# A change to a kernel

A Trainium2 kernel in Tile for eight cores. Each change is traced through the code before it is run; then its result is given, and at the end why.

## The inputs

From the reference program:

~~~python
D_MODEL = 2048
BATCH = 1
SEQ = 256
DEPTH = 1
ATTN_HEADS = 8
ATTN_HEAD_DIM = 128
MOBA_BLOCK = 256
MOBA_TOPK = 3
MOBA_Q_CHUNK = 64
REL_BUCKETS = 32
REL_MAX_DIST = 128
RET_HEADS = 8
RET_KEY_DIM = 128
RET_VAL_DIM = 256
RET_CHUNK = 128
ROPE_BASE = 10000.0
FFN_DIM = 5632
CONV_WIDTH = 3
EPS = 1e-6
ATTN_WIDTH = ATTN_HEADS * ATTN_HEAD_DIM
RET_QK_WIDTH = RET_HEADS * RET_KEY_DIM
RET_V_WIDTH = RET_HEADS * RET_VAL_DIM
IN_SPLITS = (ATTN_WIDTH, ATTN_WIDTH, ATTN_WIDTH, RET_QK_WIDTH, RET_QK_WIDTH,
             RET_V_WIDTH, RET_V_WIDTH, D_MODEL, D_MODEL)
IN_WIDTH = sum(IN_SPLITS)
N_MOD = 6
kernel_name = "hybrid_moba_retention_block"
_drawn_inputs = setup_float32
def setup_float32(seed: int = 0) -> dict:
    key = jax.random.key(0)
    ks = jax.random.split(key, 18)
    f32 = jnp.float32
    L = DEPTH
    def nrm(k, shape, scale):
        return jax.random.normal(k, shape, f32) * scale
    return {
        "x": nrm(ks[0], (BATCH, SEQ, D_MODEL), 1.0),
        "c": nrm(ks[1], (BATCH, D_MODEL), 1.0),
        "w_ada": nrm(ks[2], (L, D_MODEL, N_MOD * D_MODEL), D_MODEL ** -0.5),
        "b_ada": nrm(ks[3], (L, N_MOD * D_MODEL), 0.01),
        "norm1_g": 1.0 + nrm(ks[4], (L, D_MODEL), 0.02),
        "w_in": nrm(ks[5], (L, D_MODEL, IN_WIDTH), D_MODEL ** -0.5),
        "q_norm_g": 1.0 + nrm(ks[6], (L, ATTN_HEAD_DIM), 0.02),
        "k_norm_g": 1.0 + nrm(ks[7], (L, ATTN_HEAD_DIM), 0.02),
        "rel_bias": nrm(ks[8], (REL_BUCKETS, ATTN_HEADS), 0.3),
        "ret_norm_g": 1.0 + nrm(ks[9], (L, RET_V_WIDTH), 0.02),
        "w_attn_br": nrm(ks[10], (L, ATTN_WIDTH, D_MODEL), ATTN_WIDTH ** -0.5),
        "w_ret_br": nrm(ks[11], (L, RET_V_WIDTH, D_MODEL), RET_V_WIDTH ** -0.5),
        "w_o": nrm(ks[12], (L, D_MODEL, D_MODEL), D_MODEL ** -0.5),
        "norm2_g": 1.0 + nrm(ks[13], (L, D_MODEL), 0.02),
        "w_up": nrm(ks[14], (L, D_MODEL, 2 * FFN_DIM), D_MODEL ** -0.5),
        "conv_w": nrm(ks[15], (L, CONV_WIDTH, 2 * FFN_DIM), CONV_WIDTH ** -0.5),
        "conv_b": nrm(ks[16], (L, 2 * FFN_DIM), 0.01),
        "w_down": nrm(ks[17], (L, FFN_DIM, D_MODEL), FFN_DIM ** -0.5),
    }
def setup_float32(seed=0):
    import zlib
    import numpy as np
    out = dict(_drawn_inputs(seed))
    spreads = {}
    factors = {'b_ada': 3.424,
     'norm1_g': 5.321,
     'q_norm_g': 8.0,
     'k_norm_g': 8.0,
     'rel_bias': 10.779,
     'ret_norm_g': 8.0,
     'norm2_g': 14.28,
     'conv_b': 33.289}
    for name, (base, spread) in spreads.items():
        noise = np.random.default_rng([zlib.crc32(name.encode()), seed]).standard_normal(out[name].shape)
        drawn = base * np.exp(spread * noise) if base else spread * noise
        out[name] = __import__('jax').numpy.asarray(drawn.astype(out[name].dtype))
    for name, factor in factors.items():
        out[name] = (out[name] * factor).astype(out[name].dtype)
    return out
def setup_inputs():
    return {k: jnp.asarray(v).astype(jnp.bfloat16) for k, v in setup_float32(0).items()}
~~~

## The kernel

This version passes the check below.

~~~python
import math
import numpy as np
import ml_dtypes
import concourse.bass as bass
from concourse import mybir
BF = mybir.dt.bfloat16
F32 = mybir.dt.float32
ALU = mybir.AluOpType
ACT = mybir.ActivationFunctionType
AX = mybir.AxisListType
D = 2048
S = 256
KT = D // 128
FFN = 5632
FC = FFN // 8
EPS = 1e-6
GROUPS = [list(range(8))]
ALL8 = ("core_a", "core_b", "hbm")
def input_shard_spec():
    return {
        "x": (None, None, ALL8),
        "norm1_g": (None, ALL8),
        "norm2_g": (None, ALL8),
        "ret_norm_g": (None, ALL8),
        "rel_bias": (None, ALL8),
        "w_attn_br": (None, None, ALL8),
        "w_ret_br": (None, None, ALL8),
        "w_o": (None, None, ALL8),
        "w_down": (None, ALL8, None),
    }
def _bucket(n):
    n = np.maximum(np.asarray(n), 0)
    nf = np.maximum(n, 1).astype(np.float32)
    large = 16 + (np.log(nf / np.float32(16)) / np.float32(math.log(8.0)) * np.float32(16)).astype(np.int32)
    return np.where(n < 16, n, np.minimum(large, 31))
def _tables():
    onehot = np.zeros((33, 383), np.float32)
    for m in range(383):
        d = 255 - m
        if d >= 0:
            onehot[_bucket(d), m] = 1.0
        else:
            onehot[32, m] = 1.0
    half = 64
    freqs = np.power(np.float32(10000.0), -np.arange(half, dtype=np.float32) / half)
    ang = np.arange(S, dtype=np.float32)[None, :] * freqs[:, None]
    cos = np.concatenate([np.cos(ang), np.cos(ang)], 0)
    sin = np.concatenate([np.sin(ang), -np.sin(ang)], 0)
    rope = np.stack([cos, sin], 1)
    dec = np.zeros((8, 128, 256), np.float64)
    p = np.arange(128)[:, None]
    c = np.arange(256)[None, :]
    for h in range(8):
        g = 1.0 - 2.0 ** (-5.0 - h)
        dec[h] = np.where(c >= p, g ** np.maximum(c - p, 0), 0.0) * 128.0**-0.5
    eye = np.stack([np.eye(128), np.eye(128)[::-1]], 1)
    b = ml_dtypes.bfloat16
    return (onehot.astype(b), rope.astype(b), dec.astype(np.float32), eye.astype(b))
def kernel(tc, ins, outs):
    nc = tc.nc
    out = outs[0]
    onehot_np, rope_np, dec_np, eye_np = _tables()
    onehot_d = nc.inline_tensor(onehot_np, "onehot_tab")
    rope_d = nc.inline_tensor(rope_np, "rope_tab")
    dec_d = nc.inline_tensor(dec_np, "dec_tab")
    eye_d = nc.inline_tensor(eye_np, "eye_tab")
    ext_d = nc.dram_tensor("bias_ext", [1, 384], BF)
    V, A, T, G, SP = nc.vector, nc.scalar, nc.tensor, nc.gpsimd, nc.sync
    DI = mybir.DependencyInfo(mybir.DependencyClass.Sync, mybir.DependencyReason.DATA)
    pid = SP.partition_id()
    import contextlib
    with contextlib.ExitStack() as es:
        cst = es.enter_context(tc.sbuf_pool(name="cst", bufs=1))
        wp = es.enter_context(tc.sbuf_pool(name="wp", bufs=1))
        sb = es.enter_context(tc.sbuf_pool(name="sb", bufs=1))
        pa = es.enter_context(tc.psum_pool(name="pa", bufs=1))
        ssa = sb.tile([128, 8, 2], F32, name="ssa")
        hT8 = sb.tile([128, 2, 8, 256], BF, name="hT8")
        eva = sb.tile([128, 8, 256], BF, name="eva")
        evr = sb.tile([128, 8, 512], BF, name="evr")
        ev3s = [sb.tile([128, 8, 256], BF, name=f"ev3_{h}") for h in range(2)]
        ev4 = sb.tile([128, 2, 8, 260], BF, name="ev4")
        evs2 = sb.tile([128, 8, 2], BF, name="evs2")
        cc = es.enter_context(tc.collective(
            replica_groups=GROUPS, shared_outs=[t[:] for t in (ssa, hT8, eva, evr, *ev3s, ev4, evs2)], sems=18))
        free_sems = list(cc.sems)
        es.enter_context(tc.manual_schedule())
        def psum(tag, dt=F32):
            bufs = {"acc": 5, "tr": 2, "mv": 1}[tag]
            return pa.tile([128, 2048 // (2 if dt == BF else 4)], dt, tag=tag, bufs=bufs, name=tag)
        def xchg(dst, src, **kw):
            sem = free_sems.pop(0)
            cc.remote_dma_broadcast_einops(dst, src, remote_sem=sem, **kw)
            cc.wait_inc(sem, 16, acquire=[dst])
        chain = []
        def wload1(dst, src, depth=3):
            d = SP.dma_start(out=dst, in_=src)
            if len(chain) >= depth:
                tc.add_manual_dep(d.ins, chain[-depth].ins.name, DI, reason="bounded queue")
            chain.append(d)
            return d
        def wload(dst, src, parts=2, depth=3, gate=None):
            n = dst.shape[1]
            for a in range(0, n, n // parts):
                d = wload1(dst[:, a:a + n // parts, :], src[:, a:a + n // parts, :], depth)
                if gate is not None:
                    tc.add_manual_dep(d.ins, gate.ins.name, DI, reason="exchange first")
                    gate = None
        w8 = lambda name, shape=(KT, 256): wp.tile([128, *shape], BF, tag="w8", bufs=8, name=name)
        kview = lambda ap: ap.rearrange("(k p) n -> p k n", p=128)
        win = ins["w_in"]
        wup = ins["w_up"]
        ada = {}
        def adaload(sec, **kw):
            ada[sec] = w8(f"ada{sec}")
            wload(ada[sec][:], kview(ins["w_ada"][0, :, bass.ds(pid * 256 + sec * 2048, 256)]), **kw)
        def winload(dst, col, n, **kw):
            wload(dst, kview(win[0, :, bass.ds(pid * n + col, n)]), **kw)
        rowsC = cst.tile([16, 128], BF, name="rowsC")
        rowsP = cst.tile([20, 128], BF, name="rowsP")
        rowsB = cst.tile([44, 128], BF, name="rowsB")
        xs = sb.tile([128, 2, 256], BF, name="xs")
        A.dma_start(out=xs[:], in_=ins["x"].rearrange("o (h p) n -> p (o h) n", p=128))
        eye = cst.tile([128, 2, 128], BF, name="eye")
        G.dma_start(out=eye[:], in_=eye_d[:, :, :])
        ident = eye[:, 0, :]
        anti = eye[:, 1, :]
        A.dma_start(out=rowsC[:], in_=ins["c"].rearrange("o (r p) -> (o r) p", p=128))
        mhalf = cst.tile([128, 4], F32, name="mhalf")
        V.memset(mhalf[:], -0.5)
        warm = cst.tile([128, 2], F32, name="warm")
        A.activation(warm[:], mhalf[:, 0:2], ACT.Tanh)
        for a, n, nm in ((12, 2, "norm1_g"), (14, 2, "norm2_g"), (16, 2, "ret_norm_g"), (18, 1, "q_norm_g"),
                         (19, 1, "k_norm_g")):
            A.dma_start(out=rowsP[a:a + n, :], in_=ins[nm].rearrange("o (r p) -> (o r) p", p=128))
        adaload(1)
        SP.dma_start(out=rowsP[0:12, :],
                     in_=ins["b_ada"].rearrange("o (s n) -> (o s) n", s=6)[:, bass.ds(pid * 256, 256)]
                     .rearrange("s (j p) -> s j p", p=128))
        adaload(0)
        relc = cst.tile([33, 1], BF, name="relc")
        V.memset(relc[32:33, :], -1.0e30)
        onehot = cst.tile([33, 383], BF, name="onehot")
        rope = cst.tile([128, 2, 256], BF, name="rope")
        dec = cst.tile([128, 256], F32, name="dec")
        acts = [sb.tile([128, 256], BF, name=f"act{i}") for i in range(6)]
        V.memset(acts[5][64:128, :], 0.0)
        onesb = cst.tile([128, 1], BF, name="onesb")
        V.memset(onesb[:], 1.0)
        onesf = cst.tile([128, 128], F32, name="onesf")
        V.memset(onesf[:], 1.0)
        ss0 = sb.tile([128, 2], F32, name="ss0")
        junk = sb.tile([128, 256], BF, name="junk")
        for h in range(2):
            V.scalar_tensor_tensor(junk[:], xs[:, h, :], 1.0, xs[:, h, :], ALU.mult, ALU.mult,
                                   accum_out=ss0[:, h:h + 1])
        xchg(ssa[:], ss0[:], repeat="R p f -> S p R f")
        G.dma_start(out=relc[0:32, :], in_=ins["rel_bias"][:, :])
        G.dma_start(out=onehot[:], in_=onehot_d[:, :])
        wsec = {}
        def secload(nm, col, **kw):
            wsec[nm] = w8("w" + nm)
            winload(wsec[nm][:], col, 256, **kw)
        secload("vr", 5120)
        pt = psum("tr", BF)
        T.transpose(pt[:, 0:16], rowsC[:], ident[0:16, 0:16])
        colC = cst.tile([128, 16], F32, name="colC")
        V.tensor_copy(colC[:], pt[:, 0:16])
        th = sb.tile([128, 16], F32, name="th")
        A.activation(th[:], colC[:], ACT.Tanh, scale=0.5)
        pid_a = A.partition_id()
        cw = ins["conv_w"][0]
        for base, nt, src in ((0, 3, cw), (33, 1, ins["conv_b"])):
            for half in range(2):
                b0 = base + half * 5 * nt
                A.dma_start(out=rowsB[b0:b0 + 5 * nt, :],
                             in_=src[:, bass.ds(pid_a * FC + half * FFN, 640)].rearrange("o (r p) -> o r p", p=128))
                A.dma_start(out=rowsB[base + 10 * nt:base + 11 * nt, half * 64:half * 64 + 64],
                             in_=src[:, bass.ds(pid_a * FC + half * FFN + 640, 64)])
        pxr = psum("tr", BF)
        for h in range(2):
            for j in range(2):
                T.transpose(pxr[:, j * 256 + h * 128:j * 256 + h * 128 + 128], xs[:, h, j * 128:(j + 1) * 128], ident)
        xT = sb.tile([128, 2, 256], BF, name="xT")
        V.tensor_copy(xT[:].rearrange("p a b -> p (a b)"), pxr[:, 0:512])
        sc = sb.tile([128, 16], F32, name="sc")
        V.scalar_tensor_tensor(sc[:], th[:], 1.0, colC[:], ALU.add, ALU.mult)
        csil = sb.tile([128, 16], BF, name="csil")
        V.tensor_scalar(csil[:], sc[:], 0.5, None, ALU.mult)
        mod = sb.tile([128, 6, 2], F32, name="mod")
        def modmm(sec):
            pm = psum("mv")
            for kk in range(0, KT, 8):
                for j in range(2):
                    for k in range(kk, kk + 8):
                        T.matmul(pm[:, j:j + 1], lhsT=ada[sec][:, k, j * 128:(j + 1) * 128], rhs=csil[:, k:k + 1],
                                 start=k == 0 and j == 0, stop=k == KT - 1 and j == 1)
            return pm
        def modadd(sec, pm):
            V.tensor_tensor(mod[:, sec, :], pm[:, 0:2], b_adac[:, sec, :], ALU.add)
        rs1 = sb.tile([128, 2], F32, name="rs1")
        V.tensor_reduce(rs1[:], ssa[:].rearrange("p r h -> p h r"), op=ALU.add, axis=AX.X)
        V.tensor_scalar(rs1[:], rs1[:], 1.0 / D, EPS, ALU.mult, ALU.add)
        rstd1 = sb.tile([128, 2], F32, name="rstd1")
        G.tensor_tensor(rstd1[:], rs1[:], mhalf[:, 0:2], ALU.pow)
        xn = sb.tile([128, 2, 256], BF, tag="xn", bufs=1, name="xn")
        for h in range(2):
            V.tensor_scalar(xn[:, h, :], xs[:, h, :], rstd1[:, h:h + 1], None, ALU.mult)
        pm1 = modmm(1)
        pt2 = psum("tr", BF)
        T.transpose(pt2[:, 0:20], rowsP[:], ident[0:20, 0:20])
        colA = cst.tile([128, 20], F32, name="colA")
        V.tensor_copy(colA[:], pt2[:, 0:20])
        b_adac = colA[:, 0:12].rearrange("p (s j) -> p s j", j=2)
        g1c, g2c, grc = colA[:, 12:14], colA[:, 14:16], colA[:, 16:18]
        modadd(1, pm1)
        A1 = sb.tile([128, 2], F32, name="A1")
        V.scalar_tensor_tensor(A1[:], mod[:, 1, :], 1.0, g1c, ALU.add, ALU.mult)
        pxn = psum("tr", BF)
        for h in range(2):
            for j in range(2):
                T.transpose(pxn[:, j * 256 + h * 128:j * 256 + h * 128 + 128], xn[:, h, j * 128:(j + 1) * 128], ident)
        pm0 = modmm(0)
        modadd(0, pm0)
        hown = sb.tile([128, 2, 256], BF, name="hown")
        for j in range(2):
            ho = V.tensor_scalar(hown[:, j, :], pxn[:, j * 256:(j + 1) * 256], A1[:, j:j + 1], mod[:, 0, j:j + 1],
                                 ALU.mult, ALU.add)
            xchg(hT8[:, j], hown[:, j, :], repeat="R p f -> S p R f")
        def warm_pe(n):
            pw = psum("mv")
            for _ in range(n):
                T.matmul(pw[:, 0:256], lhsT=ident, rhs=xT[:, 0, :], start=True, stop=True)
        warm_pe(20)
        hT = [hT8[:, k % 2, k // 2, :] for k in range(KT)]
        KO = list(range(0, KT, 2)) + list(range(1, KT, 2))
        pe = psum("mv")
        T.matmul(pe[0:1, 0:383], lhsT=relc[:], rhs=onehot[:], start=True, stop=True)
        extr = sb.tile([1, 384], BF, name="extr")
        V.tensor_copy(extr[:, 0:383], pe[0:1, 0:383])
        G.dma_start(out=rope[:], in_=rope_d[:, :, :])
        G.dma_start(out=ext_d[:, 0:383], in_=extr[:, 0:383])
        biasT = cst.tile([128, 256], BF, name="biasT")
        G.dma_start(out=biasT[:], in_=bass.AP(ext_d, 0, [[1, 128], [1, 256]]))
        wqk2 = w8("wqk2")
        for i in range(2):
            winload(wqk2[:, :, i * 128:(i + 1) * 128], 3072 + 1024 * i, 128, gate=ho if i == 0 else None)
        SP.dma_start(out=dec[:], in_=dec_d[bass.ds(pid, 1), :, :].rearrange("o p c -> p (o c)"))
        secload("gr", 7168, parts=4)
        wqk = w8("wqk")
        for i in range(2):
            winload(wqk[:, :, i * 128:(i + 1) * 128], 1024 * i, 128)
        wv = wp.tile([128, KT, 128], BF, name="wv")
        winload(wv[:], 2048, 128)
        secload("ga", 9216, parts=4)
        secload("gb", 11264, parts=4)
        watt = wp.tile([128, 8, 256], BF, name="watt")
        wload(watt[:], kview(ins["w_attn_br"][0]), parts=2)
        wret = w8("wret")
        wload(wret[:], kview(ins["w_ret_br"][0]), parts=4)
        wo = w8("wo")
        wload(wo[:], kview(ins["w_o"][0]), parts=4, depth=4)
        adaload(2, parts=4, depth=4)
        adaload(4, parts=4, depth=4)
        up0 = []
        for half in range(2):
            t = w8(f"up0{half}")
            wload(t[:], kview(wup[0, :, bass.ds(pid * FC + half * FFN, 256)]), parts=4, depth=4)
            up0.append(t)
        up1 = wp.tile([128, KT, 2, 448], BF, name="up1")
        for half in range(2):
            for a in range(0, KT, 2):
                wload1(up1[:, a:a + 2, half, :], kview(wup[0, :, bass.ds(pid * FC + half * FFN + 256, 448)])[:, a:a + 2, :],
                       depth=4)
            if half == 0:
                adaload(3, parts=4, depth=4)
        wd = []
        for kt in range(0, 6, 2):
            t = w8(f"wd{kt}", (2, D))
            for i in range(2):
                rows = 128 if kt + i < 5 else 64
                wload1(t[0:rows, i, :], ins["w_down"][0, (kt + i) * 128:(kt + i) * 128 + rows, :])
                wd.append(t[:, i, :])
        adaload(5)
        pv = psum("acc")
        for h in range(2):
            for ks in (KO[:8], KO[8:]):
                for k in ks:
                    T.matmul(pv[:, h * 256:(h + 1) * 256], lhsT=hT[k][:, h * 128:(h + 1) * 128],
                             rhs=wsec["vr"][:, k, :], start=k == 0, stop=k == KT - 1)
        vR = sb.tile([128, 512], BF, name="vR")
        A.copy(vR[:], pv[:, :])
        pr = [psum("acc"), psum("acc")]
        qkr = sb.tile([128, 2, 256], BF, name="qkr")
        def rotate(qk):
            src = pr[qk][:, 0:256]
            t1 = sb.tile([128, 256], F32, tag="t1", bufs=1, name="t1")
            t2 = sb.tile([128, 256], F32, tag="t2", bufs=1, name="t2")
            V.tensor_tensor(t1[:], src, rope[:, 0, :], ALU.mult)
            V.tensor_tensor(t2[0:64, :], src[64:128, :], rope[64:128, 1, :], ALU.mult)
            V.tensor_tensor(t2[64:128, :], src[0:64, :], rope[0:64, 1, :], ALU.mult)
            V.tensor_tensor(qkr[:, qk, :], t1[:], t2[:], ALU.add)
        for qk in range(2):
            for k in range(KT):
                T.matmul(pr[qk][:, 0:256], lhsT=wqk2[:, k, qk * 128:(qk + 1) * 128], rhs=hT[k],
                         start=k == 0, stop=k == KT - 1)
            rotate(qk)
        tg = sb.tile([128, 512], BF, name="tg")
        sg = sb.tile([128, 512], BF, name="sg")
        grh = sb.tile([128, 2], F32, name="grh")
        V.tensor_scalar(grh[:], grc, 0.5, None, ALU.mult)
        def gr_mm(j):
            pg = psum("acc")
            for k in range(KT):
                T.matmul(pg[:, 0:256], lhsT=wsec["gr"][:, k, j * 128:(j + 1) * 128], rhs=hT[k],
                         start=k == 0, stop=k == KT - 1)
            A.activation(tg[:, j * 256:j * 256 + 256], pg[:, 0:256], ACT.Tanh, scale=0.5)
            return pg
        def gr_silu(j, pg):
            V.scalar_tensor_tensor(sg[:, j * 256:j * 256 + 256], tg[:, j * 256:j * 256 + 256], 1.0, pg[:, 0:256],
                                   ALU.add, ALU.mult)
        pg0 = gr_mm(0)
        pz = psum("acc")
        T.matmul(pz[:, 0:256], lhsT=qkr[:, 1, 0:128], rhs=qkr[:, 0, :], start=True, stop=True)
        T.matmul(pz[:, 256:384], lhsT=qkr[:, 1, 128:256], rhs=qkr[:, 0, 128:256], start=True, stop=True)
        sd = sb.tile([128, 384], BF, name="sd")
        V.tensor_tensor(sd[:, 0:256], pz[:, 0:256], dec[:], ALU.mult)
        V.tensor_tensor(sd[:, 256:384], pz[:, 256:384], dec[:, 0:128], ALU.mult)
        pg1 = gr_mm(1)
        py = psum("acc")
        T.matmul(py[:, 0:256], lhsT=sd[:, 0:128], rhs=vR[:, 0:256], start=True, stop=True)
        T.matmul(py[:, 256:512], lhsT=sd[:, 128:256], rhs=vR[:, 0:256], start=True, stop=False)
        T.matmul(py[:, 256:512], lhsT=sd[:, 256:384], rhs=vR[:, 256:512], start=False, stop=True)
        gr_silu(0, pg0)
        st = sb.tile([128, 2, 6], F32, name="st")
        mv = sb.tile([128, 2, 2], F32, name="mv_")
        for h in range(2):
            V.bn_stats(st[:, h, :], py[:, h * 256:(h + 1) * 256])
            V.bn_aggr(mv[:, h, :], st[:, h, :])
        ve = sb.tile([128, 2], F32, name="ve")
        V.tensor_scalar(ve[:], mv[:, :, 1], EPS, None, ALU.add)
        rsr = sb.tile([128, 2], F32, name="rsr")
        G.tensor_tensor(rsr[:], ve[:], mhalf[:, 0:2], ALU.pow)
        gr_silu(1, pg1)
        zr = sb.tile([128, 2, 256], BF, tag="xn", bufs=1, name="zr")
        for h in range(2):
            V.tensor_scalar(zr[:, h, :], py[:, h * 256:(h + 1) * 256], mv[:, h, 0:1], rsr[:, h:h + 1],
                            ALU.subtract, ALU.mult)
        pqk = [psum("acc"), psum("acc")]
        ss = sb.tile([128, 4], F32, name="ss")
        for h in range(2):
            for k in range(KT):
                T.matmul(pqk[h][:, 0:256], lhsT=hT[k][:, h * 128:(h + 1) * 128], rhs=wqk[:, k, :],
                         start=k == 0, stop=k == KT - 1)
            for qk in range(2):
                A.activation(junk[:, 0:128], pqk[h][:, qk * 128:qk * 128 + 128], ACT.Square,
                             accum_out=ss[:, h * 2 + qk:h * 2 + qk + 1])
            if h == 0:
                pzt = psum("tr", BF)
                for j in range(2):
                    for hh in range(2):
                        T.transpose(pzt[:, j * 256 + hh * 128:j * 256 + hh * 128 + 128],
                                    zr[:, hh, j * 128:(j + 1) * 128], ident)
                myr = sb.tile([128, 2, 256], BF, name="myr")
                for j in range(2):
                    V.scalar_tensor_tensor(myr[:, j, :], pzt[:, j * 256:j * 256 + 256], grh[:, j:j + 1],
                                           sg[:, j * 256:j * 256 + 256], ALU.mult, ALU.mult)
                xchg(evr[:], myr[:].rearrange("p a b -> p (a b)"), repeat="R p f -> S p R f")
        ssm = sb.tile([128, 4], F32, name="ssm")
        V.tensor_scalar(ssm[:], ss[:], 1.0 / 128, EPS, ALU.mult, ALU.add)
        rqk = sb.tile([128, 4], F32, name="rqk")
        G.tensor_tensor(rqk[:], ssm[:], mhalf[:], ALU.pow)
        qkn = sb.tile([128, 2, 2, 128], BF, name="qkn")
        for h in range(2):
            for qk in range(2):
                V.tensor_scalar(qkn[:, qk, h, :], pqk[h][:, qk * 128:qk * 128 + 128],
                                rqk[:, h * 2 + qk:h * 2 + qk + 1], None, ALU.mult)
        pva = psum("acc")
        for h in range(2):
            for k in range(KT):
                T.matmul(pva[:, h * 128:(h + 1) * 128], lhsT=hT[k][:, h * 128:(h + 1) * 128], rhs=wv[:, k, :],
                         start=k == 0, stop=k == KT - 1)
        vA = sb.tile([128, 2, 128], BF, name="vA")
        A.copy(vA[:].rearrange("p a b -> p (a b)"), pva[:, 0:256])
        pq = psum("tr", BF)
        for i in range(2):
            for h in range(2):
                T.transpose(pq[:, i * 256 + h * 128:i * 256 + h * 128 + 128], qkn[:, i, h, :], ident)
        qT = sb.tile([128, 256], BF, name="qT")
        kTt = sb.tile([128, 256], BF, name="kTt")
        V.tensor_scalar(qT[:], pq[:, 0:256], colA[:, 18:19], None, ALU.mult)
        V.tensor_scalar(kTt[:], pq[:, 256:512], colA[:, 19:20], 128.0**-0.5, ALU.mult, ALU.mult)
        def gate_mm(nm, ks, p, **kw):
            for k in ks:
                for j in range(2):
                    T.matmul(p[:, j * 256:(j + 1) * 256], lhsT=wsec[nm][:, k, j * 128:(j + 1) * 128],
                             rhs=hT[k], start=k == 0 and j == 0, stop=k == KT - 1 and j == 1)
        def gate_tanh(nm, p):
            t = sb.tile([128, 2, 256], BF, name="t" + nm)
            A.activation(t[:].rearrange("p a b -> p (a b)"), p[:], ACT.Tanh, scale=0.5)
            return t
        pga = psum("acc")
        gate_mm("ga", range(0, 4), pga)
        ps = psum("acc")
        s0, s1 = ps[:, 0:128], ps[:, 128:384]
        T.matmul(s0, lhsT=qT[:, 0:128], rhs=kTt[:, 0:128], start=True, stop=False)
        T.matmul(s0, lhsT=anti, rhs=biasT[:, 128:256], start=False, stop=True)
        T.matmul(s1, lhsT=qT[:, 128:256], rhs=kTt[:, :], start=True, stop=False)
        T.matmul(s1, lhsT=anti, rhs=biasT[:, 0:256], start=False, stop=True)
        nmx = sb.tile([128, 2], F32, name="nmx")
        sm = sb.tile([128, 2], F32, name="sm")
        pe_ = sb.tile([128, 384], F32, name="pexp")
        pn = sb.tile([128, 384], BF, name="pn")
        rsm = sb.tile([128, 2], F32, name="rsm")
        for h, (a, b) in enumerate(((0, 128), (128, 384))):
            V.tensor_reduce(nmx[:, h:h + 1], ps[:, a:b], op=ALU.max, axis=AX.X, negate=True)
            A.activation(pe_[:, a:b], ps[:, a:b], ACT.Exp, bias=nmx[:, h:h + 1], accum_out=sm[:, h:h + 1])
        V.reciprocal(rsm[:], sm[:])
        for h, (a, b) in enumerate(((0, 128), (128, 384))):
            V.tensor_scalar(pn[:, a:b], pe_[:, a:b], rsm[:, h:h + 1], None, ALU.mult)
        gate_mm("ga", range(4, 12), pga)
        pp = psum("tr", BF)
        for i in range(3):
            T.transpose(pp[:, i * 128:(i + 1) * 128], pn[:, i * 128:(i + 1) * 128], ident)
        pT = sb.tile([128, 384], BF, name="pT")
        V.tensor_copy(pT[:], pp[:, 0:384])
        gate_mm("ga", range(12, 16), pga)
        tga = gate_tanh("ga", pga)
        po = psum("acc")
        T.matmul(po[:, 0:128], lhsT=vA[:, 0, :], rhs=pT[:, 0:128], start=True, stop=True)
        T.matmul(po[:, 128:256], lhsT=vA[:, 0, :], rhs=pT[:, 128:256], start=True, stop=False)
        T.matmul(po[:, 128:256], lhsT=vA[:, 1, :], rhs=pT[:, 256:384], start=False, stop=True)
        mya = sb.tile([128, 256], BF, name="mya")
        V.tensor_copy(mya[:], po[:, 0:256])
        xchg(eva[:], mya[:], repeat="R p f -> S p R f")
        pgb = psum("acc")
        gate_mm("gb", range(16), pgb)
        tgb = gate_tanh("gb", pgb)
        A.activation(warm[:], mhalf[:, 0:2], ACT.Silu)
        x1T = sb.tile([128, 2, 256], F32, name="x1T")
        x1b = sb.tile([128, 2, 256], BF, name="x1b")
        pba = psum("acc")
        for j in range(2):
            for r in range(8):
                T.matmul(pba[:, j * 256:(j + 1) * 256], lhsT=watt[:, r, j * 128:(j + 1) * 128], rhs=eva[:, r, :],
                         start=r == 0, stop=r == 7)
        u1 = sb.tile([128, 2, 256], F32, name="u1")
        V.scalar_tensor_tensor(u1[:], tga[:], 1.0, pba[:].rearrange("p (j t) -> p j t", j=2), ALU.add, ALU.mult)
        for h in range(2):
            hs = slice(h * 128, (h + 1) * 128)
            pb = psum("acc")
            for j in range(2):
                for k in range(KT):
                    o = 256 * (k % 2) + h * 128
                    T.matmul(pb[:, j * 128:j * 128 + 128], lhsT=wret[:, k, j * 128:(j + 1) * 128],
                             rhs=evr[:, k // 2, o:o + 128], start=k == 0, stop=k == KT - 1)
            u2 = sb.tile([128, 2, 128], F32, tag="u2", bufs=2, name="u2")
            V.scalar_tensor_tensor(u2[:], tgb[:, :, hs], 1.0, pb[:, 0:256].rearrange("p (j t) -> p j t", j=2),
                                   ALU.add, ALU.mult)
            m3 = sb.tile([128, 2, 128], BF, tag="m3", bufs=2, name="m3")
            V.tensor_tensor(m3[:], u1[:, :, hs], u2[:], ALU.add)
            xchg(ev3s[h][:], m3[:].rearrange("p a b -> p (a b)"), repeat="R p f -> S p R f")
        ptb = psum("tr", BF)
        T.transpose(ptb[:, 0:44], rowsB[:], ident[0:44, 0:44])
        cv = cst.tile([128, 4, 11], F32, name="cv")
        wsum = cst.tile([128, 11], F32, name="wsum")
        V.tensor_copy(cv[:, 0:3, 0:5], ptb[:, 0:15].rearrange("p (a b) -> p a b", a=3))
        V.tensor_copy(cv[:, 0:3, 5:10], ptb[:, 15:30].rearrange("p (a b) -> p a b", a=3))
        V.tensor_copy(cv[:, 0:3, 10], ptb[:, 30:33])
        V.tensor_copy(cv[:, 3, :], ptb[:, 33:44])
        V.tensor_tensor(wsum[:], cv[:, 0, :], cv[:, 1, :], ALU.add)
        V.tensor_tensor(wsum[:], wsum[:], cv[:, 2, :], ALU.add)
        gate1h = sb.tile([128, 2], F32, name="gate1h")
        A2 = sb.tile([128, 2], F32, name="A2")
        m4s = [sb.tile([128, 260], BF, name=f"m4_{h}") for h in range(2)]
        for h in range(2):
            for j in range(2):
                V.memset(m4s[h][:, j * 129 + 128:j * 129 + 129], 0.0)
        s2b = sb.tile([128, 2], BF, name="s2b")
        def wo_mm(h):
            p = psum("acc")
            for j in range(2):
                for k in range(KT):
                    T.matmul(p[:, j * 128:j * 128 + 128], lhsT=wo[:, k, j * 128:(j + 1) * 128],
                             rhs=ev3s[h][:, k // 2, (k % 2) * 128:(k % 2) * 128 + 128], start=k == 0, stop=k == KT - 1)
            return p
        def x1_half(h, p):
            hs = slice(h * 128, (h + 1) * 128)
            sq = sb.tile([128, 2, 128], BF, tag="sq", bufs=2, name="sq")
            for j in range(2):
                V.scalar_tensor_tensor(x1T[:, j, hs], p[:, j * 128:j * 128 + 128], gate1h[:, j:j + 1], xT[:, j, hs],
                                       ALU.mult, ALU.add)
                A.activation(sq[:, j, :], x1T[:, j, hs], ACT.Square)
            return sq
        def ss_mm(h, sq):
            pss = psum("mv")
            for j in range(2):
                T.matmul(pss[:, 0:1], lhsT=sq[:, j, :], rhs=onesb[:], start=j == 0, stop=j == 1)
            V.tensor_copy(m4s[h][:, 258:260].bitcast(F32), pss[:, 0:1])
        def z_half(h):
            hs = slice(h * 128, (h + 1) * 128)
            for j in range(2):
                zi = V.tensor_scalar(m4s[h][:, j * 129:j * 129 + 128], x1T[:, j, hs], A2[:, j:j + 1], None, ALU.mult)
        def send4(h):
            xchg(ev4[:, h].bitcast(F32), m4s[h][:].bitcast(F32), repeat="R p f -> S p R f")
        po0 = wo_mm(0)
        pm2 = modmm(2)
        modadd(2, pm2)
        V.tensor_scalar(gate1h[:], mod[:, 2, :], 0.5, None, ALU.mult)
        sq0 = x1_half(0, po0)
        po1 = wo_mm(1)
        ss_mm(0, sq0)
        sq1 = x1_half(1, po1)
        pm4 = modmm(4)
        modadd(4, pm4)
        V.scalar_tensor_tensor(A2[:], mod[:, 4, :], 1.0, g2c, ALU.add, ALU.mult)
        z_half(0)
        send4(0)
        ss_mm(1, sq1)
        z_half(1)
        send4(1)
        warm_pe(20)
        G.tensor_copy(x1b[:], x1T[:])
        wmix = wp.tile([128, KT, 128], BF, name="wmix")
        def up_w(ti, k):
            if ti == 10:
                return wmix[:, k, :]
            part, c = divmod(ti, 5)
            if c < 2:
                return up0[part][:, k, c * 128:(c + 1) * 128]
            return up1[:, k, part, (c - 2) * 128:(c - 1) * 128]
        rb = sb.tile([128, 2, 128], F32, name="rb")
        def rstd2(h):
            tot = sb.tile([128, 1], F32, tag="tot", bufs=2, name="tot")
            V.tensor_reduce(tot[:], ev4[:, h, :, 258:260].bitcast(F32).rearrange("p r o -> p (r o)"),
                            op=ALU.add, axis=AX.X)
            V.tensor_scalar(tot[:], tot[:], 1.0 / D, EPS, ALU.mult, ALU.add)
            rst = sb.tile([128, 1], F32, tag="rst", bufs=2, name="rst")
            G.tensor_tensor(rst[:], tot[:], mhalf[:, 0:1], ALU.pow)
            dg = sb.tile([128, 128], F32, tag="dg", bufs=2, name="dg")
            V.tensor_scalar(dg[:], ident, rst[:, 0:1], None, ALU.mult)
            return dg
        def rstd2b(h, dg):
            prb = psum("mv")
            T.matmul(prb[:, 0:128], lhsT=onesf[:], rhs=dg[:], start=True, stop=True)
            A.copy(rb[:, h, :], prb[:, 0:128])
        def up_mm(p, ti, hs):
            for k in range(KT):
                o = (k % 2) * 129
                if hs == [0, 1]:
                    dst, rhs = p[:, 0:258], ev4[:, :, k // 2, o:o + 129]
                elif hs == "s":
                    dst, rhs = p, ev4[:, 1, k // 2, o + 128:o + 129]
                elif hs == "m":
                    dst, rhs = p[:, 0:256], ev4[:, :, k // 2, o:o + 128]
                else:
                    dst, rhs = p[:, hs * 128:hs * 128 + 128], ev4[:, hs, k // 2, o:o + 128]
                T.matmul(dst, lhsT=up_w(ti, k), rhs=rhs, start=k == 0, stop=k == KT - 1)
        stage = {}
        us = {}
        def evac_main(ti, view):
            us[ti] = sb.tile([128, 258], BF, tag="ub", bufs=9, name="ub")
            V.tensor_tensor(us[ti][:, 2:258].rearrange("p (h t) -> p h t", h=2), view, rb[:], ALU.mult)
        def evac(ti, s):
            u = us[ti]
            cbt = sb.tile([128, 1], F32, tag="cbt", bufs=4, name="cbt")
            V.tensor_scalar(u[:, 0:2], s.to_broadcast([128, 2]), -1.0, None, ALU.mult)
            V.scalar_tensor_tensor(cbt[:], s, wsum[:, ti:ti + 1], cv[:, 3, ti:ti + 1], ALU.mult, ALU.add)
            a1 = sb.tile([128, 256], F32, tag="a1", bufs=3, name="a1")
            A.activation(a1[:], u[:, 2:258], ACT.Identity, bias=cbt[:], scale=cv[:, 2, ti:ti + 1])
            b1 = sb.tile([128, 256], F32, tag="b1", bufs=3, name="b1")
            A.activation(b1[:], u[:, 1:257], ACT.Copy, scale=cv[:, 1, ti:ti + 1])
            stage[ti] = (u, (a1, b1))
        def tap1(ti):
            u, a1 = stage[ti]
            a2 = sb.tile([128, 256], F32, tag="a2", bufs=3, name="a2")
            G.tensor_tensor(a2[:], a1[0][:], a1[1][:], ALU.add)
            stage[ti] = (u, a2)
        def tap0(ti):
            u, a2 = stage[ti]
            a3 = sb.tile([128, 256], F32, tag="a3", bufs=6, name="a3")
            V.scalar_tensor_tensor(a3[:], u[:, 0:256], cv[:, 0, ti:ti + 1], a2[:], ALU.mult, ALU.add)
            stage[ti] = a3
            if ti >= 5:
                sgt = sb.tile([128, 256], F32, tag="sgt", bufs=2, name="sgt")
                src, dst = (a3[:], sgt[:]) if ti < 10 else (a3[64:128, :], sgt[0:64, :])
                A.activation(dst, src, ACT.Silu)
                stage["s", ti] = dst
        def prod(ti):
            if ti < 5:
                return
            if ti < 10:
                G.tensor_tensor(acts[ti - 5][:], stage[ti - 5][:], stage["s", ti], ALU.mult)
            else:
                G.tensor_tensor(acts[5][0:64, :], stage[10][0:64, :], stage["s", ti], ALU.mult)
        fifo = []
        def step(ti=None, s=None):
            fifo.append(ti)
            n = len(fifo)
            for lag, f in ((3, prod), (2, tap0), (1, tap1)):
                if n > lag and fifo[n - 1 - lag] is not None:
                    f(fifo[n - 1 - lag])
            if ti is not None:
                evac(ti, s)
        dg2 = sb.tile([128, 2, 128], BF, name="dg2")
        ev5 = [t[:].rearrange("p r n -> p (r n)")[:, j * 1024:(j + 1) * 1024].rearrange("p (r n) -> p r n", r=8)
               for t in (eva, evr) for j in range(2)]
        ev6 = [hT8[0:64, 0], hT8[0:64, 1]]
        for h in range(2):
            ev6.append(ev4[0:64, h].rearrange("p r n -> p (r n)")[:, 0:2048].rearrange("p (r n) -> p r n", r=8))
        m6s = [sb.tile([64, 256], BF, name=f"m6_{q}") for q in range(4)]
        def down_mm(q, kts, ps):
            for nt in range(16):
                o = (nt % 8) * 64
                for kt in kts:
                    T.matmul(ps[nt // 8][:, o:o + 64], lhsT=wd[kt][:, nt * 128:(nt + 1) * 128],
                             rhs=acts[kt][:, q * 64:q * 64 + 64], start=kt == 0 and nt % 8 == 0,
                             stop=kt == 5 and nt % 8 == 7)
        def down_out(q, ps):
            P = ev3s[q // 2][:].rearrange("p a b -> p (a b)")[:, (q % 2) * 1024:(q % 2) * 1024 + 1024]
            V.tensor_copy(P[:, 0:512], ps[0][:])
            V.tensor_copy(P[:, 512:768], ps[1][:, 0:256])
            A.copy(P[:, 768:1024], ps[1][:, 256:512])
            xchg(ev5[q], P, rearrange="R p (S f) -> S p R f")
        def finish(q):
            ts = slice(q * 64, q * 64 + 64)
            pf = psum("acc")
            for j in range(2):
                T.matmul(pf[0:64, j * 128:j * 128 + 128], lhsT=x1b[:, j, ts], rhs=ident, start=j == 0, stop=False)
            for s in range(8):
                for j in range(2):
                    T.matmul(pf[0:64, j * 128:j * 128 + 128], lhsT=ev5[q][:, s, j * 64:j * 64 + 64], rhs=dg2[:, j, :],
                             start=False, stop=s == 7 and j == 1)
            V.tensor_copy(m6s[q][:], pf[0:64, 0:256])
            xchg(ev6[q], m6s[q][:], repeat="R p f -> S p R f")
            SP.dma_start(out=out[0, ts, :].rearrange("t (r n) -> t r n", r=8), in_=ev6[q])
        pair = [(ti, psum("acc")) for ti in (0, 1)]
        for h in range(2):
            for n, (ti, p) in enumerate(pair):
                up_mm(p, ti, h)
                if n == 0:
                    dgs = rstd2(h)
            rstd2b(h, dgs)
        for ti, p in pair:
            evac_main(ti, p[:, 0:256].rearrange("p (h t) -> p h t", h=2))
        def up_main(ti):
            p = psum("acc")
            up_mm(p, ti, "m")
            evac_main(ti, p[:, 0:256].rearrange("p (h t) -> p h t", h=2))
        for ti in (5, 6, 2, 3, 4):
            up_main(ti)
        A.copy(wmix[:, :, 0:64], up1[:, :, 0, 384:448])
        pm3 = modmm(3)
        modadd(3, pm3)
        V.tensor_copy(s2b[:], mod[:, 3, :])
        xchg(evs2[:], s2b[:], repeat="R p f -> S p R f")
        V.tensor_copy(ev4[:, 1, :, 128:258:129], evs2[:])
        up_main(7)
        A.copy(wmix[:, :, 64:128], up1[:, :, 1, 384:448])
        held = (0, 5, 1, 6, 2, 7, 3, 4)
        pss = psum("mv")
        for ti in held:
            up_mm(pss[:, ti:ti + 1], ti, "s")
        sS = sb.tile([128, 8], F32, name="sS")
        V.tensor_copy(sS[:], pss[:, 0:8])
        V.memset(wd[5][64:128, :], 0.0)
        todo = list(held)
        def drain(n):
            for _ in range(n):
                ti = todo.pop(0)
                step(ti, sS[:, ti:ti + 1])
        drain(2)
        for ti, n in ((8, 5), (9, 1), (10, 0)):
            p = psum("acc")
            up_mm(p, ti, [0, 1])
            drain(n)
            evac_main(ti, p[:, 0:258].rearrange("p (h t) -> p h t", h=2)[:, :, 0:128])
            step(ti, p[:, 257:258])
        for _ in range(3):
            step()
        ps = {q: [psum("acc"), psum("acc")] for q in (0, 1)}
        for q in (0, 1):
            down_mm(q, range(0, 3), ps[q])
        for q in (0, 1):
            down_mm(q, range(3, 6), ps[q])
            down_out(q, ps[q])
        pm5 = modmm(5)
        modadd(5, pm5)
        for j in range(2):
            V.tensor_scalar(dg2[:, j, :], ident, mod[:, 5, j:j + 1], None, ALU.mult)
        ps = {q: [psum("acc"), psum("acc")] for q in (2, 3)}
        down_mm(2, range(6), ps[2])
        down_out(2, ps[2])
        finish(0)
        down_mm(3, range(6), ps[3])
        down_out(3, ps[3])
        for q in (1, 2, 3):
            finish(q)
~~~

## The check

Each version is built for the chip and then run in the instruction-level simulator with its race detector on. The run must end, and the outputs must be finite and agree with the reference within bounds. A version can fail by a data race, a semaphore race, a deadlock, NaN or inf, wrong values, a read of memory that it has not written, or a refusal by the build. The simulator fills memory that was never written with NaN and refuses most reads of bytes that still belong to an earlier tile. Tile gives a tile its slot at its first write; tiles of one tag take their slots in the order in which the code first writes them, while other ready work may be reordered; a deadlock over slots is found when the kernel is built.

## Change 1, to the kernel above

~~~diff
--- before.py
+++ after.py
@@ -267,13 +267,13 @@
             t = w8(f"up0{half}")
             wload(t[:], kview(wup[0, :, bass.ds(pid * FC + half * FFN, 256)]), parts=4, depth=4)
             up0.append(t)
+            if half == 0:
+                adaload(3, parts=4, depth=4)
         up1 = wp.tile([128, KT, 2, 448], BF, name="up1")
         for half in range(2):
             for a in range(0, KT, 2):
                 wload1(up1[:, a:a + 2, half, :], kview(wup[0, :, bass.ds(pid * FC + half * FFN + 256, 448)])[:, a:a + 2, :],
                        depth=4)
-            if half == 0:
-                adaload(3, parts=4, depth=4)
         wd = []
         for kt in range(0, 6, 2):
             t = w8(f"wd{kt}", (2, D))
@@ -647,35 +647,37 @@
             p = psum("acc")
             up_mm(p, ti, "m")
             evac_main(ti, p[:, 0:256].rearrange("p (h t) -> p h t", h=2))
-        for ti in (5, 6, 2, 3, 4):
-            up_main(ti)
-        A.copy(wmix[:, :, 0:64], up1[:, :, 0, 384:448])
         pm3 = modmm(3)
         modadd(3, pm3)
         V.tensor_copy(s2b[:], mod[:, 3, :])
         xchg(evs2[:], s2b[:], repeat="R p f -> S p R f")
+        up_main(5)
+        up_main(6)
         V.tensor_copy(ev4[:, 1, :, 128:258:129], evs2[:])
-        up_main(7)
-        A.copy(wmix[:, :, 64:128], up1[:, :, 1, 384:448])
-        held = (0, 5, 1, 6, 2, 7, 3, 4)
         pss = psum("mv")
+        held = (0, 5, 1, 6)
         for ti in held:
             up_mm(pss[:, ti:ti + 1], ti, "s")
         sS = sb.tile([128, 8], F32, name="sS")
         V.tensor_copy(sS[:], pss[:, 0:8])
-        V.memset(wd[5][64:128, :], 0.0)
         todo = list(held)
         def drain(n):
             for _ in range(n):
                 ti = todo.pop(0)
                 step(ti, sS[:, ti:ti + 1])
         drain(2)
-        for ti, n in ((8, 5), (9, 1), (10, 0)):
+        for ti in (2, 3, 4, 7, 8, 9, 10):
             p = psum("acc")
             up_mm(p, ti, [0, 1])
-            drain(n)
+            if ti in (2, 3):
+                drain(1)
             evac_main(ti, p[:, 0:258].rearrange("p (h t) -> p h t", h=2)[:, :, 0:128])
             step(ti, p[:, 257:258])
+            if ti in (4, 7):
+                o = 0 if ti == 4 else 1
+                V.tensor_copy(wmix[:, :, o * 64:o * 64 + 64], up1[:, :, o, 384:448])
+            if ti == 8:
+                V.memset(wd[5][64:128, :].bitcast(F32), 0.0)
         for _ in range(3):
             step()
         ps = {q: [psum("acc"), psum("acc")] for q in (0, 1)}
~~~

### Trace

1. The diff, hunk by hunk.
 - Hunk 1 moves `adaload(3, parts=4, depth=4)` from between the two `up1` halves to between `up00` and `up01`. It touches the order of tag "w8" (8 slots) and of the SP queue.
 - Hunk 2a moves the section-3 block, `modmm(3)` (tag "mv", 1 bank) with the `evs2` exchange, to directly after the first pair. `up_main` now runs only for 5 and 6.
 - Hunk 2b cuts `held` from eight indices to `(0, 5, 1, 6)`, while `sS` and its copy from `pss` stay 8 wide.
 - Hunk 2c runs tiles 2, 3, 4, 7, 8, 9, 10 with 258 columns. It reorders `step`, which touches tags ub, a3 and sgt.
 - Hunk 2d moves the `wmix` copies from A to V, after tiles 4 and 7. The `wd[5]` memset becomes F32 and runs after tile 8.

2. Does the new "w8" order lock? The tiles in order are ada1, ada0, vr, wqk2, gr, wqk, ga, gb, wret, wo, ada2, ada4, up00, ada3, up01, wd0, wd2, wd4, ada5. With eight slots, ada3 (14th) follows wqk (6th), up01 (15th) follows ga (7th), and wd0 follows gb. The readers of wqk and ga are the `pqk` loop and `gate_mm("ga", ...)`. They need `hT` and weights loaded earlier on SP, and nothing queued after up01. wd2 follows wret, wd4 follows ada2, and ada5 follows wo, all read before the up phase. The chain dependency `chain[-depth]` always points backwards. No cycle appears, and `ada[3]` is filled before `modmm(3)`.

3. Do the exchange semaphores still fit? The `xchg` calls are ssa 1, hT8 2, evr 1, eva 1, ev3s 2, ev4 2, evs2 1, ev5 4 and ev6 4. That makes 18, and `sems=18`. The pop order is unchanged, because the evs2 call still lies between the ev4 and ev5 calls. Source and destination are as before, and every core runs the same order.

4. Is the earlier `V.tensor_copy(ev4[:, 1, :, 128:258:129], evs2[:])` safe? It writes columns 128 and 257 for each rank. The preceding "m" products read `o:o + 128`, which is 0..127 and 129..256, so no bytes are shared. The single-half products for tiles 0 and 1 read the same ranges. The copy follows `acquire=[dst]` on evs2. The later "s" and `[0, 1]` products read columns 128 and 257 after this write in program order, and Tile adds the wait. For h=0 those columns hold the zeros memset into `m4s[0]`.

5. The bank `pss`, run by hand. `pss = psum("mv")` is a [128, 512] F32 tile in the one "mv" bank. The loop is `for ti in held: up_mm(pss[:, ti:ti + 1], ti, "s")`, with `dst, rhs = p, ev4[:, 1, k // 2, o + 128:o + 129]`, which writes one column per index.
 - Trip 1 (ti=0): 16 matmuls into column 0, `start` at k=0.
 - Trip 2 (ti=5): column 5. Trip 3 (ti=1): column 1. Trip 4 (ti=6): column 6.
 - Written: columns {0, 1, 5, 6}. Not written: {2, 3, 4, 7}.

 The next line is `V.tensor_copy(sS[:], pss[:, 0:8])`, reading columns 0..7. Before the change `held` was (0, 5, 1, 6, 2, 7, 3, 4), so all eight were written.

6. Does anything else fill columns 2, 3, 4 and 7 of this tile? Between `pss = psum("mv")` and the copy the only writers are the four trips above. The Trainium skill's PSUM page says a matmul with the first flag clears only written-bits across the bank, and that bytes it does not write keep their old data. So those columns still carry bytes of earlier tiles of the tag. `prb` wrote `prb[:, 0:128]`, and `pm3` wrote only columns 0 and 1. Columns 2, 3, 4 and 7 therefore last belonged to `prb`, and this tile never writes them. The check states that most such reads are refused. That the values go unused afterwards (`drain` takes `sS[:, ti:ti + 1]` only for 0, 5, 1, 6) does not remove the read itself, because the copy names all eight columns.

7. The new step order: drain(2) gives 0, 5. Tile 2 gives 1, then 2. Tile 3 gives 6, then 3. After that come 4, 7, 8, 9, 10, so fifo is 0, 5, 1, 2, 6, 3, 4, 7, 8, 9, 10. Products: prod(5) at the fifth step finds `stage[0]`, made at the third. prod(6) runs at the eighth step, after tap0(1) at the fifth. prod(10) runs in the last of the three empty steps. Each `evac` finds its `us[ti]`: 0, 1, 5 and 6 are made before, and the others just before their own `step`.

8. Slots in that order.
 - a3 (6): the seventh to tenth reuse tiles 5, 0, 6 and 1, already released.
 - ub (9): the tenth and eleventh take the places of tiles 0 and 5, done after their tap0.
 - sgt (2): each prod comes one step after its tap0.
 - acc (5): one bank per tile, evacuated at once.

 No lock shows in any of these.

9. `wmix` and `wd[5]`. `V.tensor_copy(wmix[:, :, 0:64], ...)` after tile 4 and the 64..127 half after tile 7 both precede `up_mm` for tile 10, the only reader. Both operands are bf16 in SBUF. `wd[5][64:128, :].bitcast(F32)` is 2048 bf16 columns read as 1024 words, starting at byte 4096 of the row in its tile, so it is aligned. It comes before `down_mm`, and rows 0..63 come from the DMA, which leaves rows 64..127 alone.

10. Weighing. The reordering of loads, steps, slots and the exchange holds up. One fault stands: `V.tensor_copy(sS[:], pss[:, 0:8])` reads four columns that no instruction writes in this tile, on every schedule and on every core. It comes before any use of `sS`, so no wrong value or NaN in an output can precede it. The forecast is a refused read of memory still holding an earlier tile's data.

Verdict before the run: it reads memory that it has not written, or goes out of bounds (chance of passing: 4 in 100).

### Result

The version read memory that it had not written, or went out of bounds.

~~~text
concourse.bass_interp.WorkerFailure: Worker process crashed during simulation: 1 (exit code 1), 2 (exit code 1), 5 (exit code 1), 6 (exit code 1), 7 (exit code 1), 8 (exit code 1)
Worker 1 raised RuntimeError: Attempt to read data for psum tensor mv_1245 (id: 44) accessed memory that's potentially conflicting with
- mv_1162 (line 90, id: 40)
(The other workers' errors are in this exception's `raised`, and on stderr.)
~~~

## Trying a fix

Steps 5 and 6 found this fault. Worker 1's `mv_1245` is `pss`, whose columns 2, 3, 4 and 7 stay unwritten; `mv_1162` is an earlier tile of that bank, likely `prb`. The copy to `sS` must name only columns 0, 1, 5 and 6.

~~~diff
--- before.py
+++ after.py
@@ -660,5 +660,6 @@
             up_mm(pss[:, ti:ti + 1], ti, "s")
         sS = sb.tile([128, 8], F32, name="sS")
-        V.tensor_copy(sS[:], pss[:, 0:8])
+        V.tensor_copy(sS[:, 0:2], pss[:, 0:2])
+        V.tensor_copy(sS[:, 5:7], pss[:, 5:7])
         todo = list(held)
         def drain(n):
~~~

The two copies read exactly the four columns that `held` fills, and `drain` reads the same four of `sS`, so its other columns may stay unwritten. One more Vector copy takes no new slot, bank or semaphore. What remains is a fault hidden behind the first in the new step order, the early `evs2` copy or the F32 memset; the recounted slots and values show none, so passing is likely. Chance of passing: 90 in 100.

The patched version passed the check.

The run confirms that narrowing the copy to columns 0, 1, 5 and 6 of `pss` ends the refusal, and that nothing hidden behind it fails the check; it was not run on a chip. The patch cures the fault: the read of the unwritten columns is gone. It costs one more Vector copy and gives up no part of the change, whose hunks no run tested alone.

## Why change 1 failed

The deciding rule comes from the stated check: most reads of bytes that still belong to an earlier tile are refused, this Vector copy's among them, whether or not the values are used afterwards. In the passing kernel the same copy was protected by the eight entries of `held`, covering columns 0 to 7.

By the code only the checker objects: `drain` took `sS` columns 0, 5, 1 and 6 alone, so the stale values reached nothing.

The trace in hindsight. The forecast was right, and steps 5 and 6 decided it. Recounted: 18 exchanges, 19 "w8" tiles with ada3 fourteenth, and the step order 0, 5, 1, 2, 6, 3, 4, 7, 8, 9, 10 all agree with the code. Step 6 names `prb` as the last writer of those columns, and the ids bear it out: in the order in which the code calls `psum`, the last `prb` is the 40th and `pss` the 44th. The patched version keeps the change's loads, steps, slots and exchange, so its pass settles the doubts of steps 2 to 4 and 7 to 9 for the change as a whole, as far as the simulator reaches.

To carry over. When a list that drives column writes into a reused PSUM tile is shortened while columns stay indexed by item number, compare the set of columns written with the range that the evacuating copy reads.
